# A change to a kernel

A Trainium2 kernel in raw Bass. Each change is traced through the code before it is run; then its result is given, and at the end why.

## The inputs

From the reference program:

~~~python
D_MODEL = 1024
BATCH = 1
SEQ = 256
DEPTH = 1
N_HEADS = 16
HEAD_DIM = 64
ATTN_WIDTH = N_HEADS * HEAD_DIM
KV_LATENT = 128
IDX_HEADS = 8
IDX_DIM = 64
TOPK_MAX = 256
Q_BLOCK = 128
RNN_WIDTH = 1024
RNN_BLOCKS = 16
RNN_BLOCK_DIM = RNN_WIDTH // RNN_BLOCKS
CONV_WIDTH = 4
LRU_C = 8.0
NORM_EPS = 1e-6
SPLITS = (ATTN_WIDTH, KV_LATENT, IDX_HEADS * IDX_DIM, IDX_DIM, IDX_HEADS, ATTN_WIDTH, RNN_WIDTH, RNN_WIDTH, 2 * D_MODEL)
IN_WIDTH = sum(SPLITS)
ROPE_THETA = 500000.0
MLA_HEADS = 8
MLA_NOPE = 64
MLA_ROPE = 32
MLA_V = 64
KV_LORA = 4 * MLA_V
Q_LORA = 3 * KV_LORA
ATTN_Q_BLOCK = 128
MOBA_HEADS = 8
MOBA_HD = 64
MOBA_ROT = MOBA_HD // 4
MOBA_BLOCK = 256
MOBA_TOPK = 3
MOBA_Q_CHUNK = 32
N_GROUPS = 4
EXPERTS_PER_GROUP = 8
N_EXPERTS = N_GROUPS * EXPERTS_PER_GROUP
EXPERT_TOPK = 2
EXPERT_FF = 256
EXPERT_BLOCK = 256
IN_WIDTH_2 = sum(IN_SPLITS)
_drawn_inputs = setup_inputs
def setup_inputs(seed=0):
    out = dict(first_inputs(seed))
    for name, value in second_inputs(seed + 1).items():
        if name != "x":
            out[name + "_2"] = value
    return out
def setup_inputs(seed=0):
    import zlib
    import numpy as np
    out = dict(_drawn_inputs(seed))
    spreads = {}
    factors = {'b_merge': 8.0,
     'kv_norm_gain': 8.0,
     'idx_ln_bias': 3.736,
     'conv_b': 2.815,
     'b_rg_a': 30.679,
     'b_rg_x': 8.0,
     'attn_norm_2': 7.525,
     'q_norm_2': 8.0,
     'kv_norm_2': 6.637,
     'b_router_group_2': 64.0,
     'final_norm_2': 21.599,
     'ffn_norm_2': 8.0,
     'b_router_expert_2': 21.76}
    for name, (base, spread) in spreads.items():
        noise = np.random.default_rng([zlib.crc32(name.encode()), seed]).standard_normal(out[name].shape)
        drawn = base * np.exp(spread * noise) if base else spread * noise
        out[name] = jnp.asarray(drawn.astype(out[name].dtype))
    for name, factor in factors.items():
        out[name] = (out[name] * factor).astype(out[name].dtype)
    return out
~~~

## The kernel

This version passes the check below. Parts that the changes do not touch are left out, as marked.

~~~python
import numpy as np
import concourse.bass as bass
from concourse import mybir
from contextlib import ExitStack
F32 = mybir.dt.float32
F32R = mybir.dt.float32r
I32 = mybir.dt.int32
U32 = mybir.dt.uint32
ACT = mybir.ActivationFunctionType
ALU = mybir.AluOpType
AX = mybir.AxisListType
P = 128
T = 256
NT = T // P
D = 1024
# ... lines 16 to 20 left out
IDXH, IDXD = 8, 64
# ... lines 22 to 30 left out
NG, EPG = 4, 8
NE = NG * EPG
FF = 256
SLOTS = 2 * T
WIN = 32
PAIRS = NE // 2
GROUPS = NE // 4
PANELS = 3 * NE
CAUSAL = P + T
UNIT = 1024
# ... lines 41 to 78 left out
CST = {}
# ... lines 80 to 86 left out
def build(nc, x_t, vecs, consts, w_widx, w_rg, w_uk, w_uv, w_kr, w_router, w_dense, w_expert, final_row, out):
    ctx = ExitStack()
    with ctx:
        def sb(name, shape, dt=F32):
            return ctx.enter_context(nc.sbuf_tensor(name, shape, dt))
        def sem(name):
            return ctx.enter_context(nc.semaphore(name))
# ... lines 94 to 115 left out
        sp = sb("sp", [P, 10, 8])
        attn = sb("attn", [P, 6 * CAUSAL])
        stat = sb("stat", [P, 2, 3, 2])
        th = sb("th", [P, 2, 2 * T])
# ... lines 120 to 130 left out
        K = 1024
        wuk = at(wu, 0, H1 // 2, 2 * HD1)
        wuv = at(wu, K, H1, HD1)
        S = at(attn, 0, 2, CAUSAL)
# ... lines 135 to 185 left out
        actT = at(small, 0, 2, 2, 2 * WIN)
        swT = at(small, 256, 2, T)
        xe = at(small, 2 * K, 2, DC, P)
        y_out = at(small, 2 * K, NT, D)
        rlogT = at(small, 4 * K, T)
        ye = at(small, 4 * K, 2, 512)
        sel = at(cst, CST["sin_mla"] + T, 2, NT, P)
        last_gain = at(cst, CST["dist"], D)
# ... lines 194 to 204 left out
        ident, ones = C("ident", P), V("ones", 0, P)
        D0, D1, L0, L1, TB, QB, OB, UB = [ctx.enter_context(nc.psum_tensor(n, [P, 512], F32))
                                          for n in ("D0", "D1", "L0", "L1", "TB", "QB", "OB", "UB")]
        DB, LB = [D0, D1], [L0, L1]
        ACC = [[D0, D1], [TB, UB]]
        arrived = [sem(f"panel_arrived_{i}") for i in range(DRING)]
        earrived = [sem(f"expert_panel_arrived_{i}") for i in range(NSLOT)]
        hi_ready, lo_ready = sem("unit_rounded"), sem("unit_rest_ready")
        SPLITS = ("x0", "x", "widx", "u", "o", "m1", "x1", "att2", "wkr", "cq", "ck", "ob", "oa", "m2")
        hi_of = {n: sem(f"{n}_rounded") for n in SPLITS}
        lo_of = {n: sem(f"{n}_rest_ready") for n in SPLITS}
        s_in = {n: sem(f"in_{n}") for n in ("x0", "x1", "vec", "cst", "widx", "wrg", "wuk", "wuv", "wkr", "wrt",
                                            "last_gain")}
        unit_done, panel_used = sem("unit_done"), sem("expert_panel_used")
        rel = {"act": sem("bank_released_by_act"), "dve": sem("bank_released_by_dve")}
        sq, ssq, rooted, rinvd, normed = [sem(n) for n in ("squared", "sumsq_ready", "rooted", "rinv_ready", "normed")]
        tanhd = sem("tanh_ready")
        vstep, astep = sem("vector_step"), sem("scalar_step")
        mean_ready, centered, kidx_ready, widx_mm, widx_ready = [sem(n) for n in (
            "mean_ready", "centered", "kidx_ready", "widx_matmul", "widx_ready")]
        idx_mm, idx_relu, idx_acc = sem("idx_scores"), sem("idx_relu"), sem("idx_accumulated")
        mask_ready = sem("mask_ready")
        padded, conv_done, gate_mm, gates, decay, sq_a, m_ready, rt_m, h_ready = [sem(n) for n in (
            "conv_padded", "conv_done", "rg_gates_matmul", "rg_gates_ready", "decay_ready", "decay_squared",
            "m_ready", "m_rooted", "gated_h_ready")]
        sp_step, sp_act, sp_ready = sem("softplus_step"), sem("softplus_act"), sem("softplus_ready")
        kk_mm, kk_ready = sem("keys_matmul"), sem("keys_ready")
        v1_mm, v1_ready = sem("values_matmul"), sem("values_ready")
        logits, biased, maxed, expd, probs = [sem(n) for n in ("logits", "biased", "maxed", "expd", "probs")]
        pt_mm, pt_ready, o_mm, o_ready = [sem(n) for n in ("probs_transposed", "pt_ready", "o_matmul", "o_ready")]
        mixed = sem("mixed_ready")
        kr_mm, kr_ready = sem("krope_matmul"), sem("krope_ready")
        swap_mm, rotated = sem("swap_matmul"), sem("moba_rotated")
        rlog_mm, rlog_kept, rlog, gate_neg, expg, topd, expt, onehot, cnt_mm, flagged = [
            sem(n) for n in ("router_matmul", "router_logits_kept", "router_logits", "group_max", "group_exp", "top2",
                             "top2_exp", "onehot_ready", "rank_matmul", "crowded_flag_ready")]
        htok_mm, htok_ready, x2_in = sem("htok_transposed"), sem("htok_ready"), sem("residual_in_psum")
        ms2_ready, folded = sem("mean_square_ready"), sem("squares_folded")
        padz = sem("pads_zero")
        picked, gathered, xe_ready, weighted, swt_mm, swt_ready = [sem(n) for n in (
            "slots_picked", "tokens_gathered", "tokens_staged", "slot_weights_ready", "slot_weights_transposed",
            "slot_weights_t_ready")]
        gu_done, gate_t, silu_e, act_ready, at_mm, at_ready, y_mm, ye_ready, comb = [sem(n) for n in (
            "gate_up_done", "expert_gate_tanh", "expert_silu", "expert_act_ready", "act_transposed", "act_t_ready",
            "down_done", "down_kept", "experts_added")]
# ... lines 250 to 255 stand in the diff
        def dense_unit(n):
            return ring[:, (n // 2) % DRING, (n % 2) * UNIT:(n % 2 + 1) * UNIT]
        def hi_unit(n):
            return ring[:, DRING + (n % HI_UNITS) // 2, (n % 2) * UNIT:(n % 2 + 1) * UNIT]
        def freed(eng, f):
# ... lines 261 to 269 left out
        def expert_panel(eng, q):
            eng.wait_ge(earrived[q % NSLOT], 16 * (q // NSLOT + 1))
            return wide_ring[q % NSLOT]
# ... lines 273 to 282 left out
        def _(sp_):
            def panel(slot, src):
                return sp_.dma_start(ring[:, slot, :], src).then_inc(arrived[slot], 16)
            sp_.dma_start(vec[:], vecs).then_inc(s_in["vec"], 16)
            for h in range(2):
                sp_.dma_start(xT[:, 4 * h:4 * h + 4, :], x_t[:, 4 * h * T:4 * (h + 1) * T].rearrange(
                    "p (c t) -> p c t", c=4)).then_inc(s_in[f"x{h}"], 16)
            panel(0, w_dense[0])
            sp_.dma_start(widx_w[:], w_widx.rearrange("p (c t) -> p c t", c=DC)).then_inc(s_in["widx"], 16)
            sp_.dma_start(cst[:, 0:NCST], consts).then_inc(s_in["cst"], 16)
            for p in range(1, DRING):
                panel(p, w_dense[p])
            sp_.dma_start(wrg, w_rg.rearrange("p (a c t) -> p a c t", a=2, c=8)).then_inc(s_in["wrg"], 16)
            sp_.dma_start(wuk, w_uk.rearrange("p (c t) -> p c t", c=8)).then_inc(s_in["wuk"], 16)
            sp_.dma_start(wuv, w_uv.rearrange("p (c t) -> p c t", c=16)).then_inc(s_in["wuv"], 16)
            sp_.dma_start(wkr[:], w_kr.rearrange("p (c t) -> p c t", c=DC)).then_inc(s_in["wkr"], 16)
            sp_.dma_start(wrt[:], w_router.rearrange("p (c t) -> p c t", c=DC)).then_inc(s_in["wrt"], 16)
            laps = DENSE_PANELS // DRING - 1
            with sp_.Fori(1, laps) as lap:
                for slot in range(DRING):
                    sp_.wait_ge(unit_done, lap * (2 * DRING) + (2 * slot + 2 - 2 * DRING))
                    sp_.dma_start(ring[:, slot, :], w_dense[bass.ds(lap * DRING + slot, 1)].rearrange(
                        "a p n -> p (a n)")).then_inc(arrived[slot], 16)
            def expert(q):
                sp_.dma_start(wide_ring[q % NSLOT], w_expert[q]).then_inc(earrived[q % NSLOT], 16)
            def dense(p):
                sp_.wait_ge(unit_done, 2 * (p - DRING) + 2)
# ... lines 310 to 314 left out
            sp_.wait_ge(o_mm, H1 + 2 * H2)
# ... lines 316 to 322 left out
            sp_.dma_start(last_gain, final_row).then_inc(s_in["last_gain"], 16)
            sp_.wait_ge(unit_done, UNIT0["out2"])
            expert(5)
            expert(6)
            sp_.wait_ge(mixed, 8)
            expert(7)
            for q, units in ((8, 134), (9, 136), (10, 138), (11, 138), (12, 140), (13, 140), (14, 140), (15, 140)):
                sp_.wait_ge(unit_done, units)
                expert(q)
            sp_.wait_ge(ssq, N_FFN + 1)
            expert(16)
            sp_.wait_ge(htok_mm, 4)
            expert(17)
            sp_.wait_ge(x2_in, 1)
            expert(18)
# ... lines 338 to 347 stand in the diff
            mm = nc.tensor.matmul
            seen = [0]
            def unit(n):
                if n >= seen[0]:
                    pe.wait_ge(lo_ready, n + 1)
                    seen[0] = n + 1
                return hi_unit(n), dense_unit(n)
            def mm3(out_, w, x, ws, xs_, start, stop):
                for m, (i, j) in enumerate(((0, 0), (0, 1), (1, 0))):
                    last = mm(out_, r32(w[i][ws]), r32(x[j][xs_]), start=start and m == 0, stop=stop and m == 2)
# ... lines 358 to 412 left out
            pe.wait_ge(s_in["cst"], 16)
            kept(pe, "ckv_kidx", 0)
            mm(OB[:, 0:T], C("mean64", P), zc[:, 1, :], start=True, stop=True).then_inc(mean_ready, 1)
# ... lines 416 to 446 left out
            def values(n):
                if n >= 2:
                    pe.wait_ge(v1_ready, n - 1)
                mm((OB, TB)[n % 2][:, :], cT[:, (n // 2) * P:(n // 2 + 1) * P],
                   wu[:, UNIT + (n % 2) * 512:UNIT + (n % 2 + 1) * 512], start=True, stop=True).then_inc(v1_mm, 1)
            pe.wait_ge(s_in["wrg"], 16)
            pe.wait_ge(s_in["wuv"], 16)
# ... lines 454 to 476 left out
            def pv_pair(a, v_of):
# ... lines 478 to 483 left out
                for j in range(2):
                    mm(dst[j][:, P:T], v_of(j, 1), PT[:, j, T:CAUSAL], start=False, stop=True,
                       skip_group_check=True).then_inc(o_mm, 1)
# ... lines 487 to 647 left out
            pe.wait_ge(s_in["wrt"], 16)
# ... lines 649 to 678 left out
            mm(QB[:, 2 * NE:4 * NE], ones, A, start=True, stop=True).then_inc(cnt_mm, 1)
            X, G, M, DN = L0, L1, OB, QB
# ... lines 681 to 689 left out
            def sw_transposes(p, release=None):
# ... lines 691 to 693 left out
                for tt in range(NT):
                    last = nc.tensor.transpose(M[:, tt * P:(tt + 1) * P], sw[:, p % 2, tt, :], ident)
# ... lines 696 to 698 left out
            def gate_up_half(p, h, x):
                w = [expert_panel(pe, 6 * p + 2 * h + e).rearrange("p (m k f) -> p m k f", m=2, k=4) for e in range(2)]
                for k in range(4):
                    for m in range(2):
                        for e in range(2):
                            at_ = (2 * m + e) * WIN
                            last = mm(G[at_:at_ + WIN, 0:FF], x(4 * h + k, e), w[e][:, m, k, :],
                                      start=(h + k == 0), stop=(h * 4 + k == DC - 1))
                return last
            def gate_up(p):
                pe.wait_ge(xe_ready, 2 * (p // 2) + 2)
                if p:
                    pe.wait_ge(act_ready, p)
                lo = 2 * WIN * (p % 2)
# ... lines 713 to 718 stand in the diff
                for k in range(2):
                    last = nc.tensor.transpose(M[:, k * P:(k + 1) * P], th[:, b, FF + k * P:FF + (k + 1) * P], ident)
                    if release and k == 0:
# ... lines 722 to 746 stand in the diff
            sw_transposes(0)
            pe.wait_ge(flagged, 1)
            uncrowded = pe.value_load(rt[0:1, 544:545].bitcast(I32), min_val=0, max_val=1)
# ... lines 750 to 756 stand in the diff
                    pe.wait_ge(act_ready, p + 1)
                    pe.wait_ge(swt_ready, p + 1)
                    act_transposes(p, release=2).then_inc(at_mm, 1)
# ... lines 760 to 772 stand in the diff
                        w = j + (p * WINDOWS + 1)
                        pe.wait_ge(picked, w + 2)
                        for c in range(DC):
                            for tt in range(NT):
                                last = mm(X[:, c * 2 * WIN:(c + 1) * 2 * WIN], htok[:, tt, c * P:(c + 1) * P],
                                          sel[:, 0, tt, 0:2 * WIN], start=(tt == 0), stop=(tt == NT - 1))
                        last.then_inc(gathered, 1)
                        pe.wait_ge(weighted, w + 2)
                        for tt in range(NT):
                            last = nc.tensor.transpose(M[:, tt * P:(tt + 1) * P], sw[:, 0, tt, :], ident)
                        last.then_inc(swt_mm, 1)
                        pe.wait_ge(xe_ready, w + 2)
                        gate_up_half(p, 0, lambda c, e: xe[:, 0, c, e * WIN:(e + 1) * WIN])
                        gate_up_half(p, 1, lambda c, e: xe[:, 0, c, e * WIN:(e + 1) * WIN]).then_inc(gu_done, 1)
                        pe.wait_ge(act_ready, w)
                        pe.wait_ge(swt_ready, w + 1)
                        act_transposes(0).then_inc(at_mm, 1)
# ... lines 790 to 801 stand in the diff
            taken = [0]
            def advance(n):
                while taken[0] < min(n, DENSE_UNITS):
                    j = taken[0]
                    if j % 2 == 0:
# ... lines 807 to 809 left out
                    A_(r32(hi_unit(j)), dense_unit(j), ACT.Copy).then_inc(hi_ready, 1)
                    taken[0] += 1
            rounding["engine"], rounding["advance"] = act, advance
            def round_pieces(name, full, hi, wait, pieces=4, per=2):
                for i in range(pieces):
                    wait(i)
                    A_(r32(hi[:, per * i:per * i + per, :]), full[:, per * i:per * i + per, :],
                       ACT.Copy).then_inc(hi_of[name], 1)
            def squares(n, src, dst=scr):
# ... lines 819 to 821 left out
                for c in range(0, nch, 2):
                    w = min(2, nch - c)
                    A_(dst[:, c:c + w, :], src(c, w), ACT.Square).then_inc(sq, 1)
            def rootmean(n):
# ... lines 826 to 829 left out
                A_(root[:], UB[:, 0:T], ACT.Sqrt, bias=sp[:, 9, 0:1], scale=1.0 / NORMS[n][1]).then_inc(rooted, 1)
            def x_in(c, w):
                act.wait_ge(s_in["x0" if c < 4 else "x1"], 16)
                return xT[:, c:c + w, :]
            act.wait_ge(s_in["vec"], 16)
            for c in range(DC):
                if c % 4 == 0:
                    act.wait_ge(s_in["x0" if c < 4 else "x1"], 16)
                A_(r32(x0_hi[:, c, :]), xT[:, c, :], ACT.Copy, scale=V("norm_gain", c)).then_inc(hi_of["x0"], 1)
# ... lines 839 to 854 left out
            A_(sp[:, 2, :], sp[:, 1, :], ACT.Exp, scale=-1.0).then_inc(sp_act, 1)
            act.wait_ge(sp_step, 3)
            A_(sp[:, 4, :], sp[:, 3, :], ACT.Ln).then_inc(sp_act, 1)
            act.wait_ge(widx_mm, 1)
            A_(widx, QB[:, 0:2 * IDXH].rearrange("p (a b) -> p a b", a=2), ACT.Copy,
               scale=float(IDXH ** -0.5)).then_inc(widx_ready, 1)
            def conv_in(i):
                bank = filled(act, "xrnn", i)
                A_(xr[:, 2 * i:2 * i + 2, CONV:CONV + T], bank[:, :].rearrange("p (a b) -> p a b", a=2),
                   ACT.Copy).then_inc(rel["act"], 1)
# ... lines 865 to 872 left out
            def q_in(i):
                bank = filled(act, "q", i)
                A_(qT[:, 2 * i:2 * i + 2, :], bank[:, :].rearrange("p (a b) -> p a b", a=2), ACT.Copy,
                   scale=float(HD1 ** -0.5)).then_inc(rel["act"], 1)
            def rg_tanh(c):
                act.wait_ge(gate_mm, c + 1)
                A_(ra[:, c, :], LB[c % 2][:, 0:T], ACT.Tanh, bias=halfb[:, 16 + c:17 + c], scale=0.5)
                A_(ib[:, c, :], LB[c % 2][:, T:2 * T], ACT.Tanh, bias=halfb[:, 24 + c:25 + c],
                   scale=0.5).then_inc(gates, 1)
            def v1_in(n):
                act.wait_ge(v1_mm, n + 1)
                A_(v1[n // 2][:, (n % 2) * 512:(n % 2 + 1) * 512], (OB, TB)[n % 2][:, :], ACT.Copy).then_inc(v1_ready, 1)
# ... lines 885 to 899 left out
            def decays(c0, c1):
                for c in range(c0, c1):
                    A_(la[:, c, :], ra[:, c, :], ACT.Exp, bias=sp[:, 8, c:c + 1], scale=sp[:, 8, c:c + 1]).then_inc(decay, 1)
                    act.wait_ge(decay, 2 * c + 1)
                    A_(ra[:, c, :], ra[:, c, :], ACT.Tanh, bias=sp[:, 7, c:c + 1], scale=sp[:, 7, c:c + 1]).then_inc(decay, 1)
                if c1 == 8:
                    for i in range(4):
                        A_(lru_m[:, 2 * i:2 * i + 2, :], la[:, 2 * i:2 * i + 2, :], ACT.Square).then_inc(sq_a, 1)
            def exps(a):
# ... lines 909 to 911 left out
                for tt in range(NT):
                    c0, n = (0, P) if tt == 0 else (P, T)
                    last = A_(E[:, a % 2, c0:c0 + n], S[:, a % 2, c0:c0 + n], ACT.Exp,
                              bias=stat[:, a % 2, 0, tt:tt + 1], accum_out=stat[:, a % 2, 1, tt:tt + 1])
                last.then_inc(expd, 1)
            def ptcopy(a):
# ... lines 918 to 920 left out
                A_(PT[:, a % 2, :], TB[:, 0:CAUSAL], ACT.Copy).then_inc(pt_ready, 1)
            def half_tanh(f, stage, i):
# ... lines 923 to 925 left out
                A_(th[:, f % 2, :], bank[:, :], ACT.Tanh, scale=0.5).then_inc(tanhd, 1)
# ... lines 927 to 934 left out
            def keys_in(m):
# ... lines 936 to 938 left out
                A_(kk[:, m % 2, :], QB[:, 0:T], ACT.Copy).then_inc(kk_ready, 1)
# ... lines 940 to 945 left out
            for m in range(H1 // 2 + 1):
# ... lines 947 to 963 left out
                if m == 2:
                    act.wait_ge(m_ready, 1)
                    A_(lru_m, lru_m, ACT.Sqrt).then_inc(rt_m, 1)
            advance(UNITS_AT[FILL0["aproj"] + 3] + HI_UNITS)
            round_pieces("m1", tm, m_hi, lambda i: act.wait_ge(mixed, i + 1))
            for i in range(4):
# ... lines 970 to 974 left out
                A_(scr[:, 2 * i:2 * i + 2, :], xT[:, 2 * i:2 * i + 2, :], ACT.Square).then_inc(sq, 1)
# ... lines 976 to 979 left out
            def keep(stage, i, dst, n=2):
                bank = filled(act, stage, i)
                A_(dst, bank[:, :].rearrange("p (a b) -> p a b", a=n), ACT.Copy).then_inc(rel["act"], 1)
# ... lines 983 to 988 left out
            A_(root[:], ss2, ACT.Sqrt, bias=sp[:, 9, 0:1], scale=1.0 / D).then_inc(rooted, 1)
# ... lines 990 to 998 left out
            def root_raw(n):
                act.wait_ge(ms2_ready, n - N_CQ + 2)
                act.wait_ge(rinvd, n)
                A_(root[:], raw_ms, ACT.Sqrt).then_inc(rooted, 1)
# ... lines 1003 to 1008 left out
            for i in range(2):
                bank = filled(act, "vb", i)
                A_(vb[:, i, :], bank[:, :], ACT.Copy).then_inc(rel["act"], 1)
            act.wait_ge(kr_ready, 1)
            A_(kh[64:96, :, :], rinv[64:96, :].unsqueeze(1).to_broadcast([32, H2, T]), ACT.Copy).then_inc(kr_ready, 1)
            advance(UNITS_AT[FILL0["uq"] + 3] + HI_UNITS)
            for i in range(2):
                bank = filled(act, "ukvv", i)
                A_(vh[:, i, :], bank[:, :], ACT.Copy).then_inc(rel["act"], 1)
            for i in range(2):
# ... lines 1019 to 1021 left out
                A_(kh[0:64, 4 * i + 1:4 * i + 4:2, :], v[64:128], ACT.Copy).then_inc(rel["act"], 1)
            for m in range(H2 + 1):
# ... lines 1024 to 1028 left out
                if m < H2:
                    bank = filled(act, "gates", m)
                    A_(tg2[:, 2 * m:2 * m + 2, :], bank[:, :].rearrange("p (a b) -> p a b", a=2), ACT.Tanh,
                       scale=0.5).then_inc(rel["act"], 1)
# ... lines 1033 to 1037 left out
            for n in range(4):
                act.wait_ge(htok_mm, n + 1)
                A_(htok[:, n // 2, (n % 2) * 512:(n % 2 + 1) * 512], LB[n % 2][:, :], ACT.Copy).then_inc(htok_ready, 1)
            for tt in range(NT):
                act.wait_ge(gate_neg, 1)
                A_(rt[:, 392 + 4 * tt:396 + 4 * tt], OB[:, tt * P:tt * P + NG], ACT.Exp,
                   bias=rt[:, 384 + tt:385 + tt], accum_out=rt[:, 386 + tt:387 + tt]).then_inc(expg, 1)
            act.wait_ge(topd, 1)
            A_(rt[:, 388:390], rt[:, 390:392], ACT.Exp).then_inc(expt, 1)
            X, G, M, DN = L0, L1, OB, QB
            def stage(g, half):
# ... lines 1049 to 1051 left out
                A_(xe[:, g % 2, 4 * half:4 * half + 4, :], X[:, :].rearrange("p (a b) -> p a b", a=4),
                   ACT.Copy).then_inc(xe_ready, 1)
            def sw_in(p):
                act.wait_ge(swt_mm, p + 1)
                if p >= 2:
                    act.wait_ge(comb, p - 1)
                A_(swT[:, p % 2, :], M[:, 0:T], ACT.Copy).then_inc(swt_ready, 1)
            def gate_tanh(b):
                return A_(th[0:2 * WIN, b, 0:FF], G[0:2 * WIN, 0:FF], ACT.Tanh, scale=0.5)
            def act_in(b):
# ... lines 1062 to 1077 stand in the diff
            act.wait_ge(flagged, 1)
            uncrowded = act.value_load(rt[0:1, 544:545].bitcast(I32), min_val=0, max_val=1)
            with act.If(uncrowded):
                for p in range(PAIRS):
                    act.wait_ge(gu_done, p + 1)
# ... lines 1083 to 1100 stand in the diff
                    with act.Fori(0, WINDOWS) as j:
                        w = j + (p * WINDOWS + 1)
                        act.wait_ge(gathered, w + 2)
                        A_(xe[:, 0, :, 0:2 * WIN], X[:, :].rearrange("p (a b) -> p a b", a=DC), ACT.Copy).then_inc(xe_ready, 1)
                        act.wait_ge(swt_mm, w + 1)
                        A_(swT[:, 0, :], M[:, 0:T], ACT.Copy).then_inc(swt_ready, 1)
                        act.wait_ge(gu_done, w)
                        gate_tanh(0).then_inc(gate_t, 1)
                        act.wait_ge(at_mm, w)
# ... lines 1110 to 1115 stand in the diff
            g = nc.gpsimd
            for n in range(DENSE_UNITS):
                pool.wait_ge(hi_ready, n + 1)
                for half in range(2):
                    cols = np.s_[:, half * UNIT // 2:(half + 1) * UNIT // 2]
                    w, h = dense_unit(n)[cols], hi_unit(n)[cols]
# ... lines 1122 to 1124 left out
        def _(dve):
# ... lines 1126 to 1131 left out
            def stt(out_, in0, scalar, in1, op0=ALU.mult, op1=ALU.mult):
                return v.scalar_tensor_tensor(out=out_, in0=in0, scalar=scalar, in1=in1, op0=op0, op1=op1)
            def norm(n, src, dst, gain, first=None, inv=rinv[:]):
# ... lines 1135 to 1138 left out
                v.reciprocal(inv, root[:]).then_inc(rinvd, 1)
# ... lines 1140 to 1142 left out
                for c in range(nch):
                    stt(dst(c), src(c), V(gain, c), inv).then_inc(normed, 1)
# ... lines 1145 to 1160 left out
            def scaled(stage, i, dst, scale):
                bank = filled(dve, stage, i)
                stt(dst, bank[:, :].rearrange("p (a b) -> p a b", a=2), scale, rinv2).then_inc(rel["dve"], 1)
# ... lines 1164 to 1169 left out
            dve.wait_ge(s_in["widx"], 16)
# ... lines 1171 to 1179 left out
            v.tensor_scalar(kiT, kiT, V("idx_ln_bias"), None, ALU.add).then_inc(kidx_ready, 1)
            scaled("qidx", 1, qi[:, 2:4, :], float(IDXD ** -0.5))
            v.tensor_scalar(sp[:, 0, :], V("lru_lambda", 0, 8), -1.0, None, ALU.mult).then_inc(sp_step, 1)
            dve.wait_ge(sp_step, 1)
            v.tensor_tensor(sp[:, 1, :], sp[:, 0, :], V("lru_lambda", 0, 8), ALU.max).then_inc(sp_step, 1)
            dve.wait_ge(sp_act, 1)
            v.tensor_scalar(sp[:, 3, :], sp[:, 2, :], 1.0, None, ALU.add).then_inc(sp_step, 1)
# ... lines 1187 to 1196 left out
            v.tensor_scalar(sp[:, 8, :], sp[:, 6, :], -LRU_C / 2, None, ALU.mult).then_inc(sp_ready, 1)
            dve.wait_ge(widx_ready, 1)
            dve.wait_ge(s_in["cst"], 16)
# ... lines 1200 to 1216 left out
            v.tensor_tensor(Dm, score, C("dist", CAUSAL), ALU.add).then_inc(mask_ready, 1)
# ... lines 1218 to 1251 left out
            def silu2(f, stage, i, dst):
                bank = DB[(FILL0[stage] + i) % 2]
                dve.wait_ge(tanhd, f + 1)
                stt(dst[:, 2 * i:2 * i + 2, :], th[:, f % 2, :].rearrange("p (a b) -> p a b", a=2), 1.0,
                    bank[:, :].rearrange("p (a b) -> p a b", a=2), ALU.add, ALU.mult).then_inc(rel["dve"], 1)
            dve.wait_ge(mask_ready, 1)
            def lru(i):
                if i == 0:
                    dve.wait_ge(sq_a, 4)
                    stt(lru_m, lru_m, 1.0, ra, ALU.add, ALU.mult).then_inc(m_ready, 1)
# ... lines 1262 to 1391 left out
            for i in range(4):
# ... lines 1393 to 1403 left out
                v.tensor_tensor(qh[64:96, h2, :], r[:, 0], r[:, 1], ALU.add).then_inc(rel["dve"], 1)
# ... lines 1405 to 1454 left out
            v.tensor_scalar(rlogT[0:NG + NE, :], QB[0:NG + NE, 0:T], V("b_router")[0:NG + NE], None,
                            ALU.add).then_inc(rlog_kept, 1)
# ... lines 1457 to 1481 left out
            v.tensor_tensor(pair(320, NE), OH[:, :, 0, :], OH[:, :, 1, :], ALU.add).then_inc(onehot, 1)
# ... lines 1483 to 1485 left out
            v.tensor_scalar(rank, pair(320, NE), -1.0, BIG, ALU.add, ALU.mult).then_inc(vstep, 1)
            count[0] += 1
            X, G = L0, L1
# ... lines 1489 to 1496 left out
            def picks(g):
                if g >= 2:
                    dve.wait_ge(gathered, 2 * g - 2)
                pick(sel[:, g % 2], slice(4 * g, 4 * g + 4)).then_inc(picked, 1)
# ... lines 1501 to 1507 left out
            def weights(p):
# ... lines 1509 to 1512 left out
                weigh(p % 2, sel[:, (p // 2) % 2, :, lo:lo + 2 * WIN], p).then_inc(weighted, 1)
# ... lines 1514 to 1518 left out
            step(v.reduce_max(tmp[:, 0:1], cnt, axis=AX.X))
            step(v.tensor_scalar(tmp[:, 0:1], tmp[:, 0:1], float(WIN), None, ALU.is_le))
# ... lines 1521 to 1524 left out
            step(v.tensor_scalar(tmp, ex, 1.0, None, ALU.add))
            step(v.tensor_tensor(tmp, tmp, sums, ALU.mult))
            step(v.reciprocal(wgt[:, :, 0], tmp))
            step(v.tensor_tensor(wgt[:, :, 1], wgt[:, :, 0], ex, ALU.mult))
            v.tensor_tensor(wv, OH[:, :, 0, :], wgt[:, :, 0:1].to_broadcast([P, NT, NE]), ALU.mult)
            step(v.tensor_tensor(part, OH[:, :, 1, :], wgt[:, :, 1:2].to_broadcast([P, NT, NE]), ALU.mult))
            step(v.tensor_tensor(wv, wv, part, ALU.add))
            weights(0)
            picks(1)
            weights(1)
            def expert_act(b, done, tanhs, n):
                t_ = th[0:2 * WIN, b, 0:FF]
                dve.wait_ge(tanhs, n)
                stt(t_, t_, 1.0, G[0:2 * WIN, 0:FF], ALU.add, ALU.mult).then_inc(done, 1)
# ... lines 1539 to 1556 stand in the diff
                    if p >= 2:
                        dve.wait_ge(at_mm, p - 1)
                    expert_act(p % 2, silu_e, gate_t, p + 1).then_inc(act_ready, 1)
                    if p + 2 < PAIRS:
                        weights(p + 2)
                    if p % 2 and (p + 3) // 2 < GROUPS:
                        picks((p + 3) // 2)
                layer_out()
            with dve.Else():
                dve.wait_ge(xe_ready, 2)
                dve.wait_ge(swt_ready, 1)
                for p in range(PAIRS):
                    with dve.Fori(0, WINDOWS) as j:
                        w = j + (p * WINDOWS + 1)
                        pick(sel[:, 0, :, 0:2 * WIN], slice(2 * p, 2 * p + 2), j * WIN).then_inc(picked, 1)
                        dve.wait_ge(picked, w + 2)
                        weigh(0, sel[:, 0, :, 0:2 * WIN], p).then_inc(weighted, 1)
                        expert_act(0, silu_e, gate_t, w).then_inc(act_ready, 1)
                        dve.wait_ge(comb, w)
# ... lines 1576 to 1586 left out
def constants():
# ... lines 1588 to 1601 left out
    def tables(rot):
        half = rot // 2
        inv = np.power(f(500000.0), -np.arange(half, dtype=f) / f(half)).astype(f)
# ... lines 1605 to 1607 left out
    rows = i % 16
# ... lines 1609 to 1615 left out
def pack(g):
# ... lines 1617 to 1620 left out
    cut = np.cumsum([0, QL, KL, ROPE, 512, 512, 512, D, D])
    cq, ck, kr, qb, kb, vb, gA, gB = [w2[:, a:b] for a, b in zip(cut[:-1], cut[1:])]
    half = ROPE // 2
    uq = g["w_uq_2"][0].reshape(QL, H2, HD2 + ROPE)
    uq = np.concatenate([uq, uq[:, :, HD2 + half:], uq[:, :, HD2:HD2 + half]], 2)
    uqu = np.pad(chunks_of(uq.reshape(QL, H2 * P)), ((0, 0), (0, 0), (0, UNIT - QL)))
    ukv = g["w_ukv_2"][0].reshape(KL, H2, 2 * HD2)
    uk = chunks_of(ukv[:, :, :HD2].reshape(KL, 512)).transpose(1, 0, 2).reshape(P, UNIT)
    uv = k_major(ukv[:, :, HD2:].reshape(KL, 512)).reshape(P, UNIT)
    parts = [chunks_of(a) for a in (np.concatenate([ckv, ki, ki], 1), qi, xr, q, ga, gr, mg,
                                    g["w_rnn_proj"][0], g["w_attn_proj"][0], g["w_out"][0], cq, ck, qb, kb)]
    parts.append(units_of(k_major(vb).reshape(P, 4 * UNIT)))
    parts += [uqu, uv[None], uk[None], chunks_of(np.concatenate([gA, gB], 1))]
    for name in ("w_o_moba_2", "w_o_mla_2"):
        parts.append(units_of(chunks_of(g[name][0]).transpose(1, 0, 2).reshape(P, 4 * UNIT)))
    parts.append(chunks_of(g["w_out_2"][0]))
    dense = np.concatenate(parts, 0)
# ... lines 1638 to 1647 stand in the diff
            "idx_ln_bias": idx2(g["idx_ln_bias"][0])[:, None], "final_norm_gain": by_chunk(g["final_norm_gain"]),
            "ones": np.ones((P, P), np.float32),
            "b_router": np.pad(np.concatenate([g["b_router_group_2"][0], g["b_router_expert_2"][0].reshape(-1)]),
                               (0, P - NG - NE))[:, None]}
    vecs = np.concatenate([cols[n] if n in cols else by_chunk(g[n][0]) for n in VEC], 1)
    rg = np.zeros((P, 2, 8, P), np.float32)
    for n, name in enumerate(("w_rg_a", "w_rg_x")):
        b = g[name][0].reshape(8, 2, 64, 64)
        for s in range(2):
            rg[64 * s:64 * s + 64, n, :, 64 * s:64 * s + 64] = b[:, s].transpose(1, 0, 2)
    wuk = g["w_uk"][0].transpose(1, 0, 2).reshape(LAT, H1 * HD1)
    wuv = g["w_uv"][0].transpose(1, 0, 2).reshape(LAT, H1 * HD1)
    wkr = k_major(np.concatenate([kr, kr[:, half:], kr[:, :half]], 1)).reshape(P, -1)
    wre = g["w_router_expert_2"][0].transpose(1, 0, 2).reshape(D, NE)
    wrt = k_major(np.concatenate([g["w_router_group_2"][0], wre], 1)).reshape(P, -1)
    x_t = g["x"][0].T.reshape(DC, P, T).transpose(1, 0, 2).reshape(P, DC * T)
    arrays = dict(x_t=x_t, vecs=vecs, consts=constants(), w_widx=k_major(wi).reshape(P, -1),
                  w_rg=rg.reshape(P, -1), w_uk=wuk, w_uv=wuv, w_kr=wkr, w_router=wrt,
# ... lines 1666 to 1680 left out
~~~

## The check

Each version is built for the chip and then run in the instruction-level simulator with its race detector on. The run must end, and the outputs must be finite and agree with the reference within bounds. A version can fail by a data race, a semaphore race, a deadlock, NaN or inf, wrong values, a read of memory that it has not written, or a refusal by the build. The simulator fills memory that was never written with NaN and refuses most reads of bytes that still belong to an earlier tile. The race detector takes semaphore waits and drains, with what follows from them, as order. Queue order serves between TensorE's matmuls and transposes, except in the row-tile case below; on another engine it does not order a compute instruction's write after an earlier compute instruction's read, whatever the distance. It also counts as data races, when nothing orders them, two engines on one PSUM bank and 32-partition quadrant, reads included; two matmuls from different row tiles of one tiling mode into one bank and quadrant; and two Pool instructions in which different Q7 cores both read or both write the same 16 partitions, the cores being counted from each operand's start partition. A wait on an engine's compute instruction covers its earlier compute instructions. Most reads of SBUF or PSUM bytes last written under another tensor's name are refused, padding included.

## Change 1, to the kernel above

~~~diff
--- before.py
+++ after.py
@@ -250,6 +250,7 @@
         x2_ready, x2_sq, x2_ms, x2_root, x2_inv, out_scaled = [sem(n) for n in (
             "layer_out_ready", "layer_out_squared", "layer_out_mean_square", "layer_out_root", "layer_out_inverse",
             "layer_out_scaled")]
+        half_added, half_scaled = sem("quarters_added"), sem("first_half_scaled")
         stored = sem("stored")
         def r32(ap):
             return bass.AP(rounded[ap.tensor.name], ap.offset, ap.ap)
@@ -338,10 +339,9 @@
             for q in range(NSLOT, PANELS):
                 sp_.wait_ge(panel_used, q + 1 - NSLOT)
                 expert(q)
-            for n in range(2 * NT):
-                sp_.wait_ge(out_scaled, n + 1)
-                sp_.dma_start(out[:, n * 512:(n + 1) * 512], y_out[:, n // 2, (n % 2) * 512:(n % 2 + 1) * 512]
-                              ).then_inc(stored, 16)
+            for tt in range(NT):
+                sp_.wait_ge(out_scaled, tt + 1)
+                sp_.dma_start(out[:, (2 * tt + 1) * 512:(2 * tt + 2) * 512], y_out[:, tt, 512:1024]).then_inc(stored, 16)
             sp_.wait_ge(stored, 16 * 2 * NT)
         @block.tensor
         def _(pe):
@@ -713,6 +713,8 @@
                 def x(c, e):
                     return xe[:, (p // 2) % 2, c, lo + e * WIN:lo + (e + 1) * WIN]
                 gate_up_half(p, 0, x).then_inc(panel_used, 2)
+                if p + 1 == PAIRS:
+                    combine(p - 1)
                 gate_up_half(p, 1, x).then_inc(gu_done, 1)
             def act_transposes(p, release=None):
                 b = p % 2
@@ -722,25 +724,45 @@
                         last.then_inc(panel_used, release)
                 return last
             def down(p, b):
-                w = [expert_panel(pe, 6 * p + 4 + e).rearrange("p (k h f) -> p k h f", k=2, h=2) for e in range(2)]
+                w = [expert_panel(pe, 6 * p + 4 + h).rearrange("p (e k f) -> p e k f", e=2, k=2) for h in range(2)]
                 for k in range(2):
                     for h in range(2):
                         for e in range(2):
                             at_ = (2 * h + e) * WIN
-                            last = mm(DN[at_:at_ + WIN, :], actT[:, b, k, e * WIN:(e + 1) * WIN], w[e][:, k, h, :],
+                            last = mm(DN[at_:at_ + WIN, :], actT[:, b, k, e * WIN:(e + 1) * WIN], w[h][:, e, k, :],
                                       start=(k == 0), stop=(k == 1))
                 return last
-            def add_experts(b, tt, stop):
+            def last_down(h):
+                w = expert_panel(pe, PANELS - 2 + h).rearrange("p (e k f) -> p e k f", e=2, k=2)
+                for k in range(2):
+                    for q in range(2):
+                        for e in range(2):
+                            at_ = (2 * q + e) * WIN
+                            last = mm((DN, X)[h][at_:at_ + WIN, 0:256], actT[:, (PAIRS - 1) % 2, k, e * WIN:(e + 1) * WIN],
+                                      w[:, e, k, q * 256:(q + 1) * 256], start=(k == 0), stop=(k == 1))
+                last.then_inc(y_mm, 1)
+            def last_combine(h):
+                pe.wait_ge(ye_ready, PAIRS + h)
+                for turn in range(2):
+                    if turn:
+                        pe.wait_ge(half_added, 2 * h + 2)
+                    for tt in range(NT):
+                        q = (tt + turn) % 2
+                        rows = slice(2 * WIN * q, 2 * WIN * (q + 1))
+                        mm(ACC[tt][h][:, q * 256:(q + 1) * 256], swT[rows, (PAIRS - 1) % 2, tt * P:(tt + 1) * P],
+                           ye[rows, (PAIRS - 1) % 2, h * 256:(h + 1) * 256],
+                           start=False, stop=True, skip_group_check=True).then_inc(x2_ready if turn else half_added, 1)
+            def add_experts(b, tt):
                 for h in range(2):
                     rows = slice(2 * WIN * h, 2 * WIN * (h + 1))
                     last = mm(ACC[tt][h][:, :], swT[rows, b, tt * P:(tt + 1) * P], ye[rows, b, :],
-                              start=False, stop=stop, skip_group_check=True)
+                              start=False, stop=False, skip_group_check=True)
                 return last
             def combine(p):
                 pe.wait_ge(ye_ready, p + 1)
                 pe.wait_ge(swt_ready, p + 1)
-                add_experts(p % 2, 0, False)
-                add_experts(p % 2, 1, False).then_inc(comb, 1)
+                add_experts(p % 2, 0)
+                add_experts(p % 2, 1).then_inc(comb, 1)
             pe.wait_ge(htok_ready, 4)
             gather(0, 0)
             gather(0, 1)
@@ -750,7 +772,7 @@
             with pe.If(uncrowded):
                 for p in range(PAIRS):
                     gate_up(p)
-                    if p:
+                    if 0 < p < PAIRS - 1:
                         combine(p - 1)
                     if p // 2 + 1 < GROUPS:
                         gather(p // 2 + 1, p % 2)
@@ -760,13 +782,13 @@
                     pe.wait_ge(at_ready, p + 1)
                     if p:
                         pe.wait_ge(ye_ready, p)
-                    down(p, p % 2).then_inc(y_mm, 1)
                     if p + 1 < PAIRS:
+                        down(p, p % 2).then_inc(y_mm, 1)
                         sw_transposes(p + 1, release=2)
-                pe.wait_ge(ye_ready, PAIRS)
-                pe.wait_ge(swt_ready, PAIRS)
-                for tt in range(NT):
-                    add_experts((PAIRS - 1) % 2, tt, True).then_inc(x2_ready, 1)
+                last_down(0)
+                last_down(1)
+                last_combine(0)
+                last_combine(1)
             with pe.Else():
                 for p in range(PAIRS):
                     with pe.Fori(0, WINDOWS) as j:
@@ -790,12 +812,12 @@
                         pe.wait_ge(at_ready, w)
                         down(p, 0).then_inc(y_mm, 1)
                         pe.wait_ge(ye_ready, w)
-                        add_experts(0, 0, False)
-                        add_experts(0, 1, False).then_inc(comb, 1)
+                        add_experts(0, 0)
+                        add_experts(0, 1).then_inc(comb, 1)
                     pe.wait_ge(comb, (p + 1) * WINDOWS)
                     nc.tensor.transpose(M[:, 0:P], ident, ident).then_inc(panel_used, 6)
-                for tt in range(NT):
-                    nc.tensor.transpose(M[:, tt * P:(tt + 1) * P], ident, ident).then_inc(x2_ready, 1)
+                for n in range(2 * NT):
+                    nc.tensor.transpose(M[:, 0:P], ident, ident).then_inc(x2_ready, 1)
         @block.scalar
         def _(act):
             A_ = nc.scalar.activation
@@ -1062,16 +1084,19 @@
                 return A_(actT[:, b], M[:, 0:2 * P].rearrange("p (a b) -> p a b", a=2)[:, :, 0:2 * WIN], ACT.Copy)
             def down_in(b):
                 return A_(ye[:, b, :], DN[:, :], ACT.Copy)
+            def out_squares(h):
+                for tt in range(NT):
+                    act.wait_ge(x2_ready, 2 * h + tt + 1)
+                    scratch = y_out[:, tt, 512:1024] if h else th[:, tt, :]
+                    A_(scratch, ACC[tt][h][:, :], ACT.Square, accum_out=stat[:, tt, 0, h:h + 1]).then_inc(x2_sq, 1)
             def layer_out():
-                act.wait_ge(x2_ready, 1)
+                act.wait_ge(x2_ms, 1)
+                A_(stat[:, :, 2, 0], stat[:, :, 1, 0], ACT.Sqrt, bias=sp[:, 9, 0:1], scale=1.0 / D).then_inc(x2_root, 1)
+                act.wait_ge(x2_inv, 1)
                 for tt in range(NT):
-                    act.wait_ge(x2_ready, tt + 1)
-                    for h in range(2):
-                        last = A_(th[:, h, :], ACC[tt][h][:, :], ACT.Square, accum_out=stat[:, tt, 0, h:h + 1])
-                    last.then_inc(x2_sq, 1)
-                    act.wait_ge(x2_ms, tt + 1)
-                    A_(stat[:, tt, 2, 0:1], stat[:, tt, 1, 0:1], ACT.Sqrt, bias=sp[:, 9, 0:1],
-                       scale=1.0 / D).then_inc(x2_root, 1)
+                    A_(y_out[:, tt, 0:512], y_out[:, tt, 0:512], ACT.Copy, scale=stat[:, tt, 1, 1:2]).then_inc(half_scaled, 1)
+                    act.wait_ge(half_scaled, tt + 1)
+                    act.dma_start(out[:, 2 * tt * 512:(2 * tt + 1) * 512], y_out[:, tt, 0:512]).then_inc(stored, 16)
             stage(0, 0)
             stage(0, 1)
             sw_in(0)
@@ -1083,18 +1108,26 @@
                     if p >= 2:
                         act.wait_ge(act_ready, p - 1)
                     gate_tanh(p % 2).then_inc(gate_t, 1)
+                    if p + 1 == PAIRS:
+                        A_(stat[:, :, 2, 0], sp[:, 9, 0:2], ACT.Sqrt)
                     if p // 2 + 1 < GROUPS:
                         stage(p // 2 + 1, p % 2)
                     act.wait_ge(at_mm, p + 1)
                     if p >= 2:
                         act.wait_ge(y_mm, p - 1)
                     act_in(p % 2).then_inc(at_ready, 1)
-                    act.wait_ge(y_mm, p + 1)
-                    if p >= 2:
-                        act.wait_ge(comb, p - 1)
-                    down_in(p % 2).then_inc(ye_ready, 1)
                     if p + 1 < PAIRS:
+                        act.wait_ge(y_mm, p + 1)
+                        if p >= 2:
+                            act.wait_ge(comb, p - 1)
+                        down_in(p % 2).then_inc(ye_ready, 1)
                         sw_in(p + 1)
+                act.wait_ge(comb, PAIRS - 2)
+                for h in range(2):
+                    act.wait_ge(y_mm, PAIRS + h)
+                    A_(ye[:, (PAIRS - 1) % 2, h * 256:(h + 1) * 256], (DN, X)[h][:, 0:256], ACT.Copy).then_inc(ye_ready, 1)
+                out_squares(0)
+                out_squares(1)
                 layer_out()
             with act.Else():
                 for p in range(PAIRS):
@@ -1110,6 +1143,8 @@
                         act_in(0).then_inc(at_ready, 1)
                         act.wait_ge(y_mm, w)
                         down_in(0).then_inc(ye_ready, 1)
+                out_squares(0)
+                out_squares(1)
                 layer_out()
         @block.gpsimd
         def _(pool):
@@ -1539,18 +1574,18 @@
                 dve.wait_ge(done, n)
                 return stt(th[0:2 * WIN, b, FF:2 * FF], t_, 0.5, G[2 * WIN:4 * WIN, 0:FF])
             def layer_out():
+                dve.wait_ge(s_in["last_gain"], 16)
                 for tt in range(NT):
-                    ms, inv = stat[:, tt, 1, 0:1], stat[:, tt, 1, 1:2]
                     dve.wait_ge(x2_sq, tt + 1)
-                    v.tensor_tensor(ms, stat[:, tt, 0, 0:1], stat[:, tt, 0, 1:2], ALU.add).then_inc(x2_ms, 1)
-                    dve.wait_ge(x2_root, tt + 1)
-                    v.reciprocal(inv, stat[:, tt, 2, 0:1]).then_inc(x2_inv, 1)
-                    dve.wait_ge(x2_inv, tt + 1)
-                    if tt == 0:
-                        dve.wait_ge(s_in["last_gain"], 16)
-                    for h in range(2):
-                        stt(y_out[:, tt, h * 512:(h + 1) * 512], ACC[tt][h][:, :], inv,
-                            last_gain[:, h * 512:(h + 1) * 512]).then_inc(out_scaled, 1)
+                    last = v.tensor_tensor(y_out[:, tt, 0:512], ACC[tt][0][:, :], last_gain[:, 0:512], ALU.mult)
+                dve.wait_ge(x2_sq, 2 * NT)
+                v.tensor_tensor(stat[:, :, 1, 0], stat[:, :, 0, 0], stat[:, :, 0, 1], ALU.add).then_inc(x2_ms, 1)
+                dve.wait_ge(x2_root, 1)
+                v.reciprocal(stat[:, :, 1, 1], stat[:, :, 2, 0]).then_inc(x2_inv, 1)
+                dve.wait_ge(x2_inv, 1)
+                for tt in range(NT):
+                    stt(y_out[:, tt, 512:1024], ACC[tt][1][:, :], stat[:, tt, 1, 1:2],
+                        last_gain[:, 512:1024]).then_inc(out_scaled, 1)
             uncrowded = dve.value_load(rt[0:1, 544:545].bitcast(I32), min_val=0, max_val=1)
             with dve.If(uncrowded):
                 for p in range(PAIRS):
@@ -1638,10 +1673,10 @@
     dense = dense.reshape(-1, 2, P, UNIT).transpose(0, 2, 1, 3).reshape(-1, P, 2 * UNIT)
     gate, up, down = (g[n][0] for n in ("w_exp_gate_2", "w_exp_up_2", "w_exp_down_2"))
     gu = np.stack([gate, up], 1).reshape(NE, 2, 2, 4, P, FF).transpose(0, 2, 4, 1, 3, 5).reshape(NE, 2, P, 2 * UNIT)
-    dn = down.reshape(NE, 2, P, D).transpose(0, 2, 1, 3).reshape(NE, P, 2 * UNIT)
+    dn = down.reshape(PAIRS, 2, 2, P, 2, 512).transpose(0, 4, 3, 1, 2, 5).reshape(PAIRS, 2, P, 2 * UNIT)
     order = []
     for e in range(0, NE, 2):
-        order += [gu[e, 0], gu[e + 1, 0], gu[e, 1], gu[e + 1, 1], dn[e], dn[e + 1]]
+        order += [gu[e, 0], gu[e + 1, 0], gu[e, 1], gu[e + 1, 1], dn[e // 2, 0], dn[e // 2, 1]]
     expert = np.stack(order)
     idx2 = lambda a: np.concatenate([a, a])
     cols = {"conv_w": g["conv_w"][0].reshape(CONV * 8, P).T, "idx_ln_gain": idx2(g["idx_ln_gain"][0])[:, None],
~~~

### Trace

1. The hunks in order.
- Two semaphores are added, `half_added` and `half_scaled`.
- SP stores only columns 512:1024 of each `tt`.
- `gate_up` calls `combine(14)` between its halves at p=15.
- `down` takes panels split by output half. `last_down` uses DN and X (QB, L0), and `last_combine` uses the four ACC banks.
- The PE loop skips `combine` at p=15 and replaces its tail. The Else branch emits four `x2_ready` transposes.
- ACT gets `out_squares`, a new `layer_out` with DMAs, a Sqrt preload and a new tail.
- DVE `layer_out` is reordered.
- `pack` relays the down weights.

2. Do packing and reading agree? `reshape(PAIRS, 2, 2, P, 2, 512)` gives (pair, e, k, p, h, f), and `transpose(0, 4, 3, 1, 2, 5)` gives (pair, h, p, e, k, f). Each panel row is 2·2·512 = 2048. The reader says `"p (e k f) -> p e k f"`, uses `w[h][:, e, k, :]`, and fetches panel 6p+4+h, which `order` fills with `dn[e // 2, h]`. For p=15 the panels are 94 and 95, equal to `PANELS - 2 + h`. The layouts match.

3. Does `last_down` put the right numbers where `last_combine` looks? Row block (2q+e)·32 of bank h, columns 0:256, holds output columns h·512+q·256 onward for expert e. ACT copies it to `ye[:, 1, h*256:(h+1)*256]`. The combine reads rows 64q to 64q+64 of that slice and adds into `ACC[tt][h][:, q*256:(q+1)*256]`. The swT rows are the two 64-row copies that `add_experts` already reads for h=0 and 1. With turn 0 and 1, each tt gets both q values once. The arithmetic agrees.

4. Is DN or X still being read when it is overwritten? At p=15 PE passes `pe.wait_ge(ye_ready, p)` = 15, which is ACT's `down_in(14)`, so DN is free. X was last filled by `gather(7, 1)` at p=13 and copied by `stage(7, 1)`. `gate_up(14)` waited for xe_ready 16, the last stage. While ACT copies DN, PE writes X, another bank. Both are closed.

5. Counts at the tail:
- y_mm is 15 after p=14, then 16 and 17. ACT waits for `PAIRS + h` = 16, 17.
- ye_ready is 15 after p=14, then 16 and 17. PE waits for 16, 17.
- comb reaches 14 with `combine(13)`, the last reader of ye slot 1, and ACT's `act.wait_ge(comb, PAIRS - 2)` asks for 14. It reaches 15 with `combine(14)`.
- `combine(14)` waits for ye_ready 15 and swt_ready 15, both raised from work PE issued by p=14.
- `sw_in(15)` asks comb 14, issued by PE at p=14.
- swt_ready 16 was awaited by PE before `act_transposes(15)`.
- panel_used ends at 15·6+4 = 94. SP needs at most 96−NSLOT, and NSLOT is at least the 19 panels (0 to 18) printed before the `range(NSLOT, PANELS)` loop.

No circular wait appears: ACT skips `down_in(15)` and nothing later asks for it.

6. Row tiles are the sharpest question, because K=64 at rows 0 and 64 now meet in the same bank. Earlier combines write D0 and TB from rows 0:64, D1 and UB from rows 64:128. `last_combine(0)`, turn 0, writes D0 from rows 0 and TB from rows 64. TB's earlier writer is `combine(14)`. The second `gate_up_half` follows it on PE and raises gu_done 16; ACT, DVE (`act_ready`), then PE's wait for act_ready 16 form a chain back to PE, and a wait covers the earlier instructions. Turn 1 swaps the tiles after `pe.wait_ge(half_added, 2 * h + 2)`: 2 for h=0, with both turn-0 matmuls counted. For h=1, D1 gets rows 0 and UB rows 64; the older writers are again behind that chain, and turn 1 waits for 4. Within a turn the two tiles go to different banks. No unordered pair remains.

7. Does accumulation survive the split? Every call has `start=False`, so no bits are cleared, and the bits in ACC were set by earlier whole-bank writes. The Trainium skill's PSUM page has a matmul without first_mm add where the bit is set. G's group is interrupted by `combine(14)`, but that writes other banks.

8. PSUM readers: x2_ready 1, 2 mean D0, TB complete; 3, 4 mean D1, UB. `act.wait_ge(x2_ready, 2 * h + tt + 1)` asks exactly those. PE then writes only D1 and UB while ACT reads D0 or TB. DVE waits `x2_sq` tt+1 before reading `ACC[tt][0]`, by which time ACT has moved to another bank. DVE reads D1 and UB after x2_sq 4. No bank is shared at one time, and each DVE instruction has one PSUM tensor.

9. Scratch bytes. `th[:, tt, :]` was last read by PE's `act_transposes`, before x2_ready. The h=1 scratch is `y_out[:, tt, 512:1024]`, the same bytes of `small` as xe; PE's last xe read is gate_up(15), also before x2_ready. DVE overwrites that scratch only after x2_sq 4. DVE writes `y_out[:, tt, 0:512]` without an increment, but ACT waits `x2_inv` 1, raised by a later DVE instruction, so those writes are covered. The tensor is the same `small`, thus no foreign name.

10. Statistics: `out_squares` fills `stat[:, tt, 0, h]` four times; DVE adds after x2_sq 4, raises x2_ms, ACT roots both, DVE inverts and waits on its own x2_inv before using the scalar. Result is ACC·gain·inv in either half order. The preload writes `stat[:, :, 2, 0]` on ACT, and the later Sqrt rewrites it; at_ready, PE and y_mm lie between, so the two are ordered.

11. The preload reads `sp[:, 9, 0:2]`, while the printed code reads only `sp[:, 9, 0:1]`. Is element 1 written? The line that fills sp row 9 is left out; no printed line shows it narrow. This stays an open risk, not a finding.

12. Stores: ACT scales in place, waits half_scaled tt+1, then sends columns 2tt·512; SP sends (2tt+1)·512 after out_scaled tt+1. Four DMAs give stored 64, and `sp_.wait_ge(stored, 16 * 2 * NT)` asks 64, the full total, so partial increments cannot satisfy it. The DMA page allows issue from ACT.

13. Else branch: four transposes into M raise x2_ready to 4 after every comb wait; M's ACT readers finished before at_ready and swt_ready. `out_squares` and `layer_out` follow in both ACT branches, so the counts of x2_sq and stored match. One earlier loose point, the old `x2_ready` pair of increments, is fully replaced.

14. Weighing: no fault was found on the printed lines. The riskiest new access is the row-tile swap in one ACC bank, closed by `pe.wait_ge(half_added, 2 * h + 2)`. The remaining doubt is the unseen writer of `sp[:, 9, 1]`. The forecast is a pass.

Verdict before the run: it passes the check (chance of passing: 80 in 100).

### Result

The version passed the check. It also gave the right result on a Trainium2 chip.

## Why change 1 passed

A near version failed with a data race:

~~~text
PsumBankConflict: PSUM bank conflict (core 0): PE WRITE(D0) and the earlier PE WRITE(D0) both use PSUM bank 0, partitions 0-31, and nothing orders them: the earlier instruction is PE instruction #4573 and engine PE is only synchronized with PE instructions through #4564. PSUM collision: two Tensor Engine matmuls from different row tiles (stationary operands at SBUF partitions 0 and 64, tiling mode 64x128) write the same PSUM bank quadrant (partitions 0-127 and 0-127) without ordering. The PE array runs different row tiles of one tiling mode concurrently; on trn2 this is NRT error 1004 (PSUM_COLLISION) at 4 or more fp32 columns per matmul and silently wrong sums at 1-2 columns.
[cut]
~~~

From that version to this one:

~~~diff
--- before.py
+++ after.py
@@ -251,5 +251,5 @@
             "layer_out_ready", "layer_out_squared", "layer_out_mean_square", "layer_out_root", "layer_out_inverse",
             "layer_out_scaled")]
-        half_scaled = sem("first_half_scaled")
+        half_added, half_scaled = sem("quarters_added"), sem("first_half_scaled")
         stored = sem("stored")
         def r32(ap):
@@ -744,11 +744,13 @@
             def last_combine(h):
                 pe.wait_ge(ye_ready, PAIRS + h)
-                for tt in range(NT):
-                    for q in range(2):
+                for turn in range(2):
+                    if turn:
+                        pe.wait_ge(half_added, 2 * h + 2)
+                    for tt in range(NT):
+                        q = (tt + turn) % 2
                         rows = slice(2 * WIN * q, 2 * WIN * (q + 1))
-                        last = mm(ACC[tt][h][:, q * 256:(q + 1) * 256], swT[rows, (PAIRS - 1) % 2, tt * P:(tt + 1) * P],
-                                  ye[rows, (PAIRS - 1) % 2, h * 256:(h + 1) * 256],
-                                  start=False, stop=True, skip_group_check=True)
-                    last.then_inc(x2_ready, 1)
+                        mm(ACC[tt][h][:, q * 256:(q + 1) * 256], swT[rows, (PAIRS - 1) % 2, tt * P:(tt + 1) * P],
+                           ye[rows, (PAIRS - 1) % 2, h * 256:(h + 1) * 256],
+                           start=False, stop=True, skip_group_check=True).then_inc(x2_ready if turn else half_added, 1)
             def add_experts(b, tt):
                 for h in range(2):
~~~

The change could most easily have broken at the final combine, which adds two K=64 products into every `ACC[tt][h]` bank, one from rows 0:64 of `swT` and `ye` and one from rows 64:128. The PSUM skill page and the message give the rule: two matmuls from different row tiles of one tiling mode may not write one bank and quadrant unordered, and TensorE queue order does not serve there.

The near version looped `for q in range(2)` inside `for tt`, so D0 got the q=0 and then the q=1 matmul with no wait between. The message reports PE against PE on D0, stationary operands at partitions 0 and 64, PE synchronized only through #4564 while the earlier write is #4573. That is this q pair for tt=0, h=0: among the expert combines only `last_combine` writes D0 from partition 64, and the repair changes the order of matmuls and the waits in that loop alone.

Here `q = (tt + turn) % 2` sends turn 0 to D0 from row 0 and TB from row 64, which are different banks. `pe.wait_ge(half_added, 2 * h + 2)` then waits for both before turn 1 swaps the tiles: 2 for h=0, 4 for h=1. The older opposite-tile writes, from `combine(14)`, lie behind `gu_done`, `act_ready` and PE's wait for `act_ready` 16. The run on the chip also gave the right result.

The trace in hindsight. The forecast was right. Step 6 decided it: it names the row-tile pair, the swap and the waits for 2 and 4, and the near version's message confirms the hazard.

Step 8 is false where it says "PE then writes only D1 and UB while ACT reads D0 or TB". ACT may read D0 once `x2_ready` is 1, while PE's turn-1 matmul into TB is still pending. The banks still differ, so its conclusion stands.

Step 5's bound "at least the 19 panels" rests on left-out lines, since neither `NSLOT` nor the loads of panels 0 to 4 are printed. Step 11 left open who writes `sp[:, 9, 1]`; the pass settles that the preload's read was not refused as unwritten.

To carry over. When a change makes matmuls of one tiling mode with stationary operands at partitions 0 and 64 add into one PSUM bank and quadrant, check that a wait or an explicit drain separates the two row tiles in that bank, including from older writes by the other tile.
